# A change to a kernel

A Trainium2 kernel in raw Bass. Each change is traced through the code before it is run; then its result is given, and at the end why.

## The inputs

From the reference program:

~~~python
D_MODEL = 1024
BATCH = 1
SEQ = 128
DEPTH = 1
DEC_BATCH = 1
DEC_SEQ = 256
PAST_LEN = 128
GRID_W = 64
D_CONV = D_MODEL
D_RNN = D_MODEL
N_RNN_HEADS = 8
RNN_HEAD_DIM = D_RNN // N_RNN_HEADS
CONV_MIX_W = 3
CONV_MIX_LEFT = 1
RNN_CONV_W = 4
RNN_CONV_LEFT = 2
RG_C = 8.0
N_GROUPS = 4
EXPERTS_PER_GROUP = 8
N_EXPERTS = N_GROUPS * EXPERTS_PER_GROUP
TOP_K = 2
D_EXPERT = 512
EPS = 1e-6
D_IN = 3 * D_CONV + 2 * D_RNN + 2 * D_MODEL
IN_SPLITS = (D_CONV, 2 * D_CONV, 3 * D_CONV, 3 * D_CONV + D_RNN, 3 * D_CONV + 2 * D_RNN,
             3 * D_CONV + 2 * D_RNN + D_MODEL)
F32 = jnp.float32
kernel_name = 'hybrid_conv_rglru_hmoe_diffusion_step'
~~~

The reference program's inputs, by name, type and shape:

~~~text
x_prompt: float32 [1, 128, 1024]
x_sample: float32 [1, 256, 1024]
state_rnn: float32 [1, 1, 2, 1024]
c: float32 [1, 1024]
c_ctx: float32 [1024]
w_ada: float32 [1, 1024, 6144]
b_ada: float32 [1, 6144]
g_norm1: float32 [1, 1024]
g_norm2: float32 [1, 1024]
w_in: float32 [1, 1024, 7168]
conv_w: float32 [1, 3, 1024]
w_conv_out: float32 [1, 1024, 1024]
rnn_conv_w: float32 [1, 4, 1024]
rnn_conv_b: float32 [1, 1024]
w_gate_a: float32 [1, 2, 8, 128, 128]
b_gate_a: float32 [1, 2, 1024]
w_gate_x: float32 [1, 2, 8, 128, 128]
b_gate_x: float32 [1, 2, 1024]
lam: float32 [1, 2, 1024]
w_rnn_out: float32 [1, 1024, 1024]
w_o: float32 [1, 1024, 1024]
w_router_group: float32 [1, 1024, 4]
b_router_group: float32 [1, 4]
w_router_expert: float32 [1, 1024, 32]
b_router_expert: float32 [1, 32]
w1: float32 [1, 32, 1024, 512]
w3: float32 [1, 32, 1024, 512]
w2: float32 [1, 32, 512, 1024]
g_final: float32 [1024]
~~~

## The kernel

This version passes the check below. Parts that the changes do not touch are left out, as marked.

~~~python
from contextlib import ExitStack
import concourse.bass as bass
from concourse import mybir
F32 = mybir.dt.float32
F32R = mybir.dt.float32r
U32 = mybir.dt.uint32
I32 = mybir.dt.int32
ALU = mybir.AluOpType
ACT = mybir.ActivationFunctionType
AX_X = mybir.AxisListType.X
P = 128
EPS = 1e-6
RG_C = 8.0
GRID_W = 64
def layer_program(nc, x_prompt, x_sample, state_rnn, c, c_ctx, w_ada, b_ada, g_norm1, g_norm2, w_in,
# ... lines 16 to 18 left out
    D = w_o.shape[1]
    NP_TOK = x_prompt.shape[1]
    NS_TOK = x_sample.shape[1]
    T = NP_TOK + NS_TOK
    TT = T // P
    KD = D // P
    NG = w_router_group.shape[2]
    NE = w_router_expert.shape[2]
    EG = NE // NG
    FE = w1.shape[3]
    JF = FE // P
    assert NP_TOK == P and D == 1024 and FE == 512 and NS_TOK % GRID_W == 0
    CW = 512
    CT = CW // P
    SLOTS = 4
    MSLOTS = 6
    SUBS = 3
    QUART = KD * CW // 4
    BANKS = 6
    GAP = 3
    S0 = NP_TOK + GAP
    TG = S0 + NS_TOK
    ROWS = NS_TOK // GRID_W
    CG = 1 + NP_TOK + 1 + ROWS * (GRID_W + 1)
    CAP = 80
    OB = 4
    OC = (T - CAP) // OB
    OT = OB * OC
    assert CAP + OT == T
# ... lines 48 to 54 stand in the diff
    ada_v = w_ada[0].rearrange("(k p) n -> p k n", p=P)
    win_v = w_in[0].rearrange("(k p) n -> p k n", p=P)
    wco_v = w_conv_out[0].rearrange("(k p) n -> p k n", p=P)
    wro_v = w_rnn_out[0].rearrange("(k p) n -> p k n", p=P)
# ... lines 59 to 63 left out
    stream, chunks = [], []
    def add_chunk(kind, half):
        chunks.append((kind, half))
        for m in range(CT):
            stream.append((kind, CT * half + m))
    def add_gates(b):
        for h in (2 * b, 2 * b + 1):
            for d in range(2):
                for x in range(2):
                    stream.append(("gate", h, d, x))
    W_IN = [("xr", 0), 0, ("xr", 1), 1, ("c", 0), ("v", 0), 2, ("g", 0), ("c", 1), 3, ("b", 0), ("v", 1),
# ... lines 75 to 92 stand in the diff
        stream += [("wo", t, 0), ("wo", t, 1)]
        if t >= 1:
            stream += [("h2T", t - 1, 0), ("h2T", t - 1, 1), ("route", t - 1)]
    stream += [("h2T", TT - 1, 0), ("h2T", TT - 1, 1), ("route", TT - 1)]
    stream += [("rank", t) for t in range(TT)] + [("count",), ("list",)]
    N_OF = {s: n for n, s in enumerate(stream)}
    C_OF = {s: n for n, s in enumerate(chunks)}
# ... lines 100 to 102 left out
    with ExitStack() as ctx:
        def sb(name, shape, dt=F32):
            return ctx.enter_context(nc.sbuf_tensor(name, shape, dt))
        def sem(name):
            return ctx.enter_context(nc.semaphore(name))
# ... lines 108 to 122 left out
        h_hl = over("h_hl", "ra", [P, 2, KD, T], F32R)
# ... lines 124 to 127 left out
        hs_hl = over("hs_hl", "gw", [P, 2, KD, T], F32R)
        assert MHL + CHUNK <= sizes["ra"] and 8 * KD * T <= sizes["gw"] + sizes["cp"]
        xcy = over("xcy", "xcy", [P, KD * TG])
# ... lines 131 to 133 left out
        subs = over("subs", "sub", [P, SUBS, 2, QUART], F32R)
        oh = sb("oh", [P, 2 * TT * 2 * NE + TT * NE + TT * 2 * CAP])
        pT = sb("pT", [P, NPAR])
        ident = sb("ident", [P, P])
        ones = sb("ones", [P, P])
        before = sb("before", [P, P])
# ... lines 140 to 149 stand in the diff
        stat = sb("stat", [P, 3, 3, TT])
        wr = sb("wr", [P, KD, NG + NE])
        br = sb("br", [P, NG + NE])
        lg = sb("lg", [P, TT, 8])
        rt = sb("rt", [P, TT, 64])
        rti = sb("rti", [P, TT, 16], U32)
        rank = sb("rank", [P, TT, 2])
        wts = sb("wts", [P, TT, 2])
        slot_f = sb("slot_f", [P, TT, 2])
        slot_u = sb("slot_u", [P, TT, 2], U32)
        main_w = sb("main_w", [P, TT, 2])
        lists = sb("lists", [CAP, NE], U32)
        idx = [sb(f"idx{s}", [CAP, 1], U32) for s in range(2)]
        cmax = sb("cmax", [P, 1])
# ... lines 164 to 169 stand in the diff
        pick = oh[:, 0:n_oh].rearrange("p (t k e) -> p t k e", t=TT, k=2)
        tok_oh = oh[:, n_oh:2 * n_oh].rearrange("p (t k e) -> p t k e", t=TT, k=2)
        both = oh[:, 2 * n_oh:2 * n_oh + TT * NE].rearrange("p (t e) -> p t e", t=TT)
# ... lines 173 to 176 left out
        G1, A2, B2 = mod_sb[:, 0], mod_sb[:, 1], mod_sb[:, 2]
        x_rows = hg[:, :].rearrange("p (t d) -> p t d", t=TT)
        xc = xcy[:, :].rearrange("p (k t) -> p k t", k=KD)
        ya_in = xcy[:, 0:KD * T].rearrange("p (k t) -> p k t", k=KD)
# ... lines 181 to 187 left out
        SA = lru[:, 0:KD * T].rearrange("p (k t) -> p k t", k=KD)
        SB = lru[:, KD * T:2 * KD * T].rearrange("p (k t) -> p k t", k=KD)
        cpad = cp[:, 0:4 * CG].rearrange("p (m t) -> p m t", m=4)
        ycv = cp[:, 4 * CG:].rearrange("p (m t) -> p m t", m=4)
        G2 = cp[:, 0:2 * D].rearrange("p (c d) -> p c d", c=2)
        gfin = cp[:, 2 * D:3 * D]
        gtmp = xrp[:, :, 0:T]
# ... lines 195 to 201 stand in the diff
        h2 = xcy[:, 0:2 * D].rearrange("p (b d) -> p b d", b=2)
        h2T = xcy[:, 2 * D:3 * D].rearrange("p (k t) -> p k t", k=KD)
        row_junk = lru[:, KD * T:KD * T + D]
        xg = xcy[:, 0:2 * D].rearrange("p (b d) -> p b d", b=2)
        y_sb = lru[:, 0:2 * D].rearrange("p (b d) -> p b d", b=2)
        xgT = lru[:, 2 * D:2 * D + 2 * KD * CAP].rearrange("p (b k t) -> p b k t", b=2, k=KD)
# ... lines 208 to 219 left out
        o_rows = ring[:, 1, 0:2 * D].rearrange("p (b d) -> p b d", b=2)
        o_junk = ring[:, 1, 2 * D:3 * D]
        landed = [sem(f"chunk_landed{s}") for s in range(MSLOTS)]
        hi_ready = sem("hi_ready")
# ... lines 224 to 229 stand in the diff
        x_in = sem("x_in")
        x_again = sem("x_rows_again")
        gate_w_in = sem("gate_w_in")
        router_in = sem("router_in")
        consts = sem("consts")
# ... lines 235 to 240 left out
        xs_ready = sem("xs_ready")
# ... lines 242 to 244 left out
        ya_split = sem("ya_split")
        hs_split = sem("hs_split")
# ... lines 247 to 252 left out
        root_done = sem("gate_roots")
        batch_done = sem("scans_done")
        c_ready = sem("c_ready")
# ... lines 256 to 265 stand in the diff
        h2_out = [sem(f"h2_out{t}") for t in range(TT)]
        tops_ready = sem("tops_ready")
        texp_ready = sem("top_exps_ready")
# ... lines 269 to 317 left out
        def wait_tile(eng, name):
            eng.wait_ge(tile_done, N_OF[name] + 1)
        def wait_read(eng, name):
            n = N_OF[name]
            eng.wait_ge(bank_free[n % BANKS], n // BANKS + 1)
        def quarter_of(kind, tile_):
# ... lines 324 to 334 stand in the diff
            if q in VQ:
                eng.wait_ge(lo_v, VQ.index(q) + 1)
            else:
                eng.wait_ge(lo_p, PQ.index(q) + 1)
        def write_lo(eng, q, done):
            src, pair = quarter(q)
            eng.wait_ge(hi_ready, q + 1)
            eng.tensor_tensor(pair[:, 1], src, pair[:, 0].bitcast(F32), ALU.subtract).then_inc(done, 1)
        def wait_chunk(eng, n):
            eng.wait_ge(landed[n % SLOTS], 16 * (n // SLOTS + 1))
        def wait_chunk_used(eng, n):
            if n < NSPLIT:
                wait_split(eng, 4 * n + 3)
            else:
                wait_tile(eng, ("wo", TT - 1, chunks[n][1]))
# ... lines 350 to 357 left out
        def slot_k(n):
            return ring[:, n % SLOTS, :].rearrange("p (k n) -> p k n", k=KD)
# ... lines 360 to 365 left out
        def _(eng):
            for n, (kind, half) in enumerate(chunks):
                if n >= SLOTS:
                    wait_chunk_used(eng, n - SLOTS)
                eng.dma_start(slot_k(n), chunk_src(kind, half)).then_inc(landed[n % SLOTS], 16)
            def load_pair(i, first):
                for s in range(2):
                    for m, (src, used) in enumerate(((w1_v, up_done), (w3_v, gate_done), (w2_v, down_done))):
# ... lines 374 to 376 left out
                        elif q == 2:
                            wait_tile(eng, ("yb", KD - 1))
# ... lines 379 to 382 left out
                        dst = moe_slots[q]
                        if m == 2:
                            dst = dst.rearrange("p (j n) -> p j n", j=JF)
# ... lines 386 to 467 left out
        def _(eng):
            def open_tile(name):
                n = N_OF[name]
                if n >= BANKS:
                    eng.wait_ge(bank_free[n % BANKS], n // BANKS)
                return bank[n % BANKS]
            def transpose_params(j, rows):
                ps = open_tile(("par", j))
                eng.wait_ge(params_in[j], 16 * (7 if j == 0 else 6))
                eng.transpose(ps[:, 0:rows], par_rows[0:rows, j, :], ident[0:rows, 0:rows])\
                    .then_inc(tile_done, 1)
            def transpose_x(k):
                ps = open_tile(("xT", k))
# ... lines 481 to 497 stand in the diff
                    q = quarter_of(kind, CT * half + m)
                    _, pair = quarter(q)
                    wait_split(eng, q)
                    for k in range(KD):
                        if ready is not None and m == 0:
                            eng.wait_ge(ready, k + 1)
                        eng.matmul(ps[:, 0:T], pair[:, 1, k, :], x[:, 0, k, :], start=(k == 0), stop=False)
                        eng.matmul(ps[:, 0:T], pair[:, 0, k, :], x[:, 1, k, :], start=False, stop=False)
                        mm = eng.matmul(ps[:, 0:T], pair[:, 0, k, :], x[:, 0, k, :],
                                        start=False, stop=(k == KD - 1))
                    mm.then_inc(tile_done, 1)
            def gates(b):
                for h in (2 * b, 2 * b + 1):
                    eng.wait_ge(xc_ready, h + 1)
                    for d in range(2):
                        for x in range(2):
                            ps = open_tile(("gate", h, d, x))
                            eng.matmul(ps[:, 0:TG], gw[:, x, d, h, :], xc[:, h, :],
                                       start=True, stop=True).then_inc(tile_done, 1)
            eng.wait_ge(consts, 6)
            transpose_params(0, NPA)
            transpose_params(1, NPAR - NPA)
            eng.wait_ge(xs_ready, TT)
# ... lines 521 to 528 stand in the diff
                        eng.wait_ge(gate_w_in, 64)
# ... lines 530 to 548 stand in the diff
                    n = C_OF[("wo", half)]
                    wait_chunk(eng, n)
                    for k in range(KD):
                        if t == 0 and half == 0:
                            eng.wait_ge(merged_ready, k + 1)
                        mm = eng.matmul(ps[:, :], SA[:, k, t * P:(t + 1) * P], slot_k(n)[:, k, :],
                                        start=(k == 0), stop=(k == KD - 1))
                    mm.then_inc(tile_done, 1)
            def route(t):
                for half in range(2):
# ... lines 559 to 561 left out
                    for m in range(4):
                        k = 4 * half + m
                        mm = eng.transpose(ps[:, m * P:(m + 1) * P], h2[:, t % 2, k * P:(k + 1) * P],
                                           ident[:, :])
                    mm.then_inc(tile_done, 1)
# ... lines 567 to 570 left out
                for k in range(KD):
                    mm = eng.matmul(ps[:, 0:NG + NE], h2T[:, k, :], wr[:, k, :],
                                    start=(k == 0), stop=(k == KD - 1))
                mm.then_inc(tile_done, 1)
# ... lines 575 to 579 left out
            for t in range(TT):
# ... lines 581 to 584 left out
                eng.matmul(ps[:, 0:NE], before[:, :], both[:, t, :], start=(t == 0), stop=True)\
                    .then_inc(tile_done, 1)
            ps = open_tile(("count",))
            for t in range(TT):
                mm = eng.matmul(ps[:, 0:NE], ones[:, :], both[:, t, :], start=(t == 0), stop=(t == TT - 1))
            mm.then_inc(tile_done, 1)
            ps = open_tile(("list",))
            eng.wait_ge(onehots_ready, TT)
            for t in range(TT):
                for k in range(2):
                    mm = eng.matmul(ps[0:CAP, 0:NE], rank_oh[:, t, k, :], tok_oh[:, t, k, :],
# ... lines 596 to 600 left out
            def transpose_rows(e, s, land):
                eng.wait_ge(xg_in[s], land)
                rows = xg[0:CAP, s, :].rearrange("t (p k) -> t k p", k=KD)
                for k in range(KD):
                    b, m = k // 4, k % 4
                    mm = eng.transpose(bank[b][:, m * CAP:(m + 1) * CAP], rows[:, k, :],
                                       ident[0:CAP, 0:CAP])
                mm.then_inc(xg_used, 1)
            def expert(i, s, first, last):
# ... lines 610 to 612 left out
                for m, (b, done) in enumerate(((2, up_done), (3, gate_done))):
# ... lines 614 to 616 left out
                    for j in range(JF):
                        for k in range(KD):
                            mm = eng.matmul(bank[b][:, j * CAP:(j + 1) * CAP],
# ... lines 620 to 631 left out
                for half in range(2):
                    for j in range(JF):
                        mm = eng.matmul(bank[4 + half][0:CAP, :], z[:, s, j * CAP:(j + 1) * CAP],
# ... lines 635 to 647 left out
            with eng.If(most > CAP):
                eng.wait_ge(y_a, NE)
                eng.wait_ge(y_v, NE)
                for b in range(OB):
                    for t in range(TT):
                        for k in range(2):
                            eng.wait_ge(o_onehot, (b * TT + t) * 2 + k + 1)
                            mm = eng.matmul(bank[0][0:OC, b * NE:(b + 1) * NE],
# ... lines 656 to 659 left out
                with eng.Fori(0, NE) as e:
                    eng.wait_ge(o_xg_in, e * (16 * OB) + 16 * OB)
                    for b in range(OB):
                        rows = oxg[0:OC, b, :].rearrange("t (p k) -> t k p", k=KD)
                        eng.wait_ge(o_xgT, e * (2 * OB) + 2 * b + 1)
                        for k in range(KD):
                            mm = eng.transpose(bank[k // 4][:, (k % 4) * OC:(k % 4 + 1) * OC],
                                               rows[:, k, :], ident[0:OC, 0:OC])
                        mm.then_inc(o_trans, 1)
# ... lines 669 to 671 left out
                    for j in range(JF):
                        eng.wait_ge(o_z, e * JF + j + 1)
                        for m in range(2):
                            w = ring[:, m, :].rearrange("p (k n) -> p k n", k=KD)
                            for k in range(KD):
                                mm = eng.matmul(bank[2 + m][:, 0:OT], w[:, k, j * P:(j + 1) * P],
                                                oxgT[:, k, :], start=(k == 0), stop=(k == KD - 1))
                            mm.then_inc(o_prod, 1)
# ... lines 680 to 682 left out
                    for b in range(OB):
                        eng.wait_ge(o_y, e * (2 * OB) + 2 * b + 1)
                        for half in range(2):
                            for j in range(JF):
                                mm = eng.matmul(bank[4 + half][0:OC, :], oz[:, j, b * OC:(b + 1) * OC],
                                                w[:, j, half * 512:(half + 1) * 512],
                                                start=(j == 0), stop=(j == JF - 1))
                        mm.then_inc(o_down, 1)
        @block.scalar
        def _(eng):
            steps = [0]
            def then(ins):
                ins.then_inc(step_a, 1)
                steps[0] += 1
                eng.wait_ge(step_a, steps[0])
            def tile(name):
                n = N_OF[name]
                eng.wait_ge(tile_done, n + 1)
                return bank[n % BANKS], bank_free[n % BANKS]
            fed = [0]
            def feed(last_q):
                while fed[0] <= min(last_q, 4 * NSPLIT - 1):
                    q = fed[0]
                    src, pair = quarter(q)
# ... lines 707 to 715 stand in the diff
                eng.dma_start(dst, src).then_inc(sem_, 16)
            a, b = par_rows[:, 0, :], par_rows[:, 1, :]
            rows_of(a[BADA:48, :], b_ada[0].rearrange("(r p) -> r p", p=P), params_in[0])
# ... lines 719 to 755 left out
            eng.activation(cvec[:, :, :], pT[:, CCTX:CCTX + 2 * KD].rearrange("p (c k) -> p k c", c=2),
                           ACT.Silu).then_inc(cvec_ready, 1)
            eng.wait_ge(cvec_ready, 1)
            eng.activation(cst[:, :, 0:2], cvec[:, :, :], ACT.Copy).then_inc(cvec_ready, 1)
            for k in range(KD):
                ps, free = tile(("xT", k))
# ... lines 762 to 769 stand in the diff
            eng.wait_ge(pads_zero, 2)
            def copy_xr(h):
                ps, free = tile(("xr", h))
                if h >= 2:
                    eng.wait_ge(xc_ready, h - 1)
                eng.activation(xrp[:, h % 2, 2:2 + NP_TOK], ps[:, 0:NP_TOK], ACT.Copy)
# ... lines 776 to 778 left out
            def gate_sigmoids(b):
                if b >= 1:
                    eng.wait_ge(batch_done, b)
                for h in (2 * b, 2 * b + 1):
                    for d in range(2):
                        for x, (dst, bias) in enumerate(((r_b, BGA), (i_b, BGX))):
                            ps, free = tile(("gate", h, d, x))
                            col = bias + d * KD + h
                            eng.activation(dst[:, d, h % 2, :], ps[:, 0:TG], ACT.Sigmoid,
                                           bias=pT[:, col:col + 1]).then_inc(free, 1)
            def gate_exps(b):
                for h in (2 * b, 2 * b + 1):
                    for d in range(2):
                        for x in range(2):
                            n = N_OF[("gate", h, d, x)]
                            eng.wait_ge(bank_free[n % BANKS], n // BANKS + 1)
                if b == 0:
                    eng.wait_ge(rate_ready, 1)
                for h in (2 * b, 2 * b + 1):
                    for d in range(2):
                        col = d * KD + h
                        eng.activation(a_b[:, d, h % 2, :], r_b[:, d, h % 2, :], ACT.Exp,
                                       scale=rate[:, 0, col:col + 1]).then_inc(exp_done, 1)
                for h in (2 * b, 2 * b + 1):
                    for d in range(2):
                        col = d * KD + h
                        eng.activation(r_b[:, d, h % 2, :], r_b[:, d, h % 2, :], ACT.Tanh,
                                       scale=rate[:, 1, col:col + 1]).then_inc(exp_done, 1)
# ... lines 807 to 819 left out
            def gelus(half):
                for m in range(CT):
# ... lines 822 to 827 left out
                    eng.activation(gtmp[:, k % 2, :], ps[:, 0:T], ACT.Gelu_apprx_tanh).then_inc(free, 1)
                    feed_behind("g", k)
            def follow(kind, half):
                for m in range(CT):
                    feed_behind(kind, CT * half + m)
# ... lines 833 to 862 left out
            for kind, dst in (("ma", SA), ("mb", SB)):
                for k in range(KD):
                    ps, free = tile((kind, k))
                    eng.activation(dst[:, k, :], ps[:, 0:T], ACT.Sigmoid).then_inc(free, 1)
                    feed_behind(kind, k)
                    if kind == "mb":
                        eng.wait_ge(hg_ready, KD)
                        eng.activation(hs_hl[:, 0, k, :], hs[:, k, :], ACT.Copy).then_inc(act_hi, 1)
# ... lines 871 to 905 stand in the diff
                    if half == 0 and t >= 1:
                        wait_tile(eng, ("route", t - 1))
                    eng.activation(h2T[:, 4 * half:4 * half + 4, :].rearrange("p k t -> p (k t)"),
                                   ps[:, :], ACT.Copy).then_inc(free, 1)
# ... lines 910 to 930 left out
            def transposed(e, s):
                eng.wait_ge(xg_used, e + 1)
                eng.activation(xgT[:, s, 0:4, :].rearrange("p k t -> p (k t)"), bank[0][:, 0:4 * CAP],
                               ACT.Copy).then_inc(xgT_a, 1)
            def expert_pair(i, first, last):
                for s in range(2):
                    e = i * 2 + s
                    eng.wait_ge(up_done, e + 1)
                    eng.activation(sil, bank[2][:, 0:JF * CAP], ACT.Silu).then_inc(silu_done, 1)
# ... lines 940 to 944 left out
                    eng.activation(y_sb[0:CAP, s, 0:512], bank[4][0:CAP, :], ACT.Copy).then_inc(y_a, 1)
# ... lines 946 to 955 left out
            with eng.If(most > CAP):
                with eng.Fori(0, NE) as e:
# ... lines 958 to 962 left out
                    for j in range(JF):
                        eng.wait_ge(o_prod, e * (2 * JF) + 2 * j + 1)
                        eng.wait_ge(o_z, e * JF + j + 1)
                        eng.activation(osil, bank[2][:, 0:OT], ACT.Silu).then_inc(o_silu, 1)
                    for b in range(OB):
                        eng.wait_ge(o_down, e * OB + b + 1)
                        eng.activation(oy[0:OC, 0:512], bank[4][0:OC, :], ACT.Copy).then_inc(o_y, 1)
# ... lines 970 to 973 left out
            for t in range(TT):
# ... lines 975 to 981 left out
                dst = y_prompt[0] if t == 0 else y_sample[0, (t - 1) * P:t * P, :]
                eng.dma_start(dst, o_rows[:, t % 2, :]).then_inc(out_sent[t], 16)
# ... lines 984 to 987 left out
        def _(eng):
            steps = [0]
            def then(ins):
                ins.then_inc(step_v, 1)
                steps[0] += 1
                eng.wait_ge(step_v, steps[0])
            def tile(name):
                n = N_OF[name]
                eng.wait_ge(tile_done, n + 1)
                return bank[n % BANKS], bank_free[n % BANKS]
            eng.memset(cpad, 0.0).then_inc(pads_zero, 1)
            eng.memset(lg[:, :, :], -3.0e38)
            def mean_square(norm, sl):
                eng.tensor_scalar(stat[:, norm, 1, sl], stat[:, norm, 0, sl], 1.0 / D, EPS,
                                  ALU.mult, ALU.add).then_inc(mean_ready, 1)
# ... lines 1003 to 1006 left out
            for t in range(TT):
                eng.tensor_scalar(xs[:, t, :], x_in_rows[:, t, :], stat[:, 0, 0, t:t + 1], None, ALU.mult)\
                    .then_inc(xs_ready, 1)
            for j, (a, b) in enumerate(((0, NPA), (NPA, NPAR))):
                ps, free = tile(("par", j))
                eng.tensor_copy(pT[:, a:b], ps[:, 0:b - a]).then_inc(free, 1)
# ... lines 1013 to 1018 stand in the diff
            then(eng.tensor_scalar(sp[:, 2, :], sp[:, 1, :], 2.0, None, ALU.add))
            then(eng.reciprocal(sp[:, 3, :], sp[:, 2, :]))
            then(eng.tensor_tensor(sp[:, 2, :], sp[:, 1, :], sp[:, 3, :], ALU.mult))
            then(eng.tensor_tensor(sp[:, 3, :], sp[:, 2, :], sp[:, 2, :], ALU.mult))
            then(eng.tensor_scalar(sp[:, 4, :], sp[:, 3, :], 1.0 / 17, None, ALU.mult))
            for odd in (15, 13, 11, 9, 7, 5, 3):
                then(eng.scalar_tensor_tensor(out=sp[:, 4, :], in0=sp[:, 4, :], scalar=1.0 / odd,
                                              in1=sp[:, 3, :], op0=ALU.add, op1=ALU.mult))
            then(eng.scalar_tensor_tensor(out=sp[:, 4, :], in0=sp[:, 4, :], scalar=1.0,
                                          in1=sp[:, 2, :], op0=ALU.add, op1=ALU.mult))
            then(eng.tensor_scalar(sp[:, 5, :], pT[:, LAM:NPAR], -1.0, 0.0, ALU.mult, ALU.max))
            then(eng.scalar_tensor_tensor(out=sp[:, 5, :], in0=sp[:, 4, :], scalar=2.0,
# ... lines 1031 to 1048 stand in the diff
            then(last)
            for k in range(KD):
                wait_read(eng, ("xT", k))
                for cnd, (a, b) in enumerate(((0, NP_TOK), (NP_TOK, T))):
                    last = eng.tensor_scalar(xTr[:, k, a:b], xTr[:, k, a:b], A1[:, k, cnd:cnd + 1],
                                             mod[:, k, cnd:cnd + 1], ALU.mult, ALU.add)
                last.then_inc(h_whole, 1)
            def split_lo(x_hl, x, k, count, done):
                eng.wait_ge(act_hi, count)
                eng.tensor_tensor(x_hl[:, 1, k, :], x[:, k, :], x_hl[:, 0, k, :].bitcast(F32), ALU.subtract)\
                    .then_inc(done, 1)
# ... lines 1060 to 1062 left out
            def conv_rnn(h):
# ... lines 1064 to 1067 left out
                for tap in range(1, 4):
                    col = RCW + tap * KD + h
# ... lines 1070 to 1075 left out
            def gate_inputs(b):
                for h in (2 * b, 2 * b + 1):
                    for d in range(2):
                        n = N_OF[("gate", h, d, 1)]
                        eng.wait_ge(bank_free[n % BANKS], n // BANKS + 1)
# ... lines 1081 to 1087 left out
            def scans(b):
# ... lines 1089 to 1093 left out
                for hh in range(2):
# ... lines 1095 to 1097 left out
                    last = eng.tensor_tensor_scan(r_b[:, 1, hh, ::-1], a_b[:, 1, hh, ::-1],
# ... lines 1099 to 1106 left out
            def conv_grid(half):
                for m in range(CT):
# ... lines 1109 to 1120 left out
                    dst = ycv[:, m, 0:CG - 2]
                    then(eng.tensor_scalar(dst, src[:, 0:CG - 2], pT[:, CVW + k:CVW + k + 1], None, ALU.mult))
                    for tap in range(1, 3):
                        col = CVW + tap * KD + k
# ... lines 1125 to 1143 left out
            def times_gelu(half):
                for m in range(CT):
                    k = CT * half + m
                    n = N_OF[("g", k)]
                    eng.wait_ge(bank_free[n % BANKS], n // BANKS + 1)
# ... lines 1149 to 1166 left out
            times_b(0)
            conv_grid(1)
            times_b(1)
            times_gelu(1)
# ... lines 1171 to 1204 stand in the diff
                    cols = slice(half * CW, (half + 1) * CW)
                    ps, free = tile(("wo", t, half))
                    eng.tensor_tensor(wo_tmp, ps[:, :], G1[:, cnd, cols], ALU.mult).then_inc(free, 1)
                    eng.wait_ge(free, N_OF[("wo", t, half)] // BANKS + 1)
                    ins = eng.tensor_tensor(x_rows[:, t, cols], x_rows[:, t, cols], wo_tmp, ALU.add)
# ... lines 1210 to 1214 left out
            def norm2(t):
                cnd = 0 if t == 0 else 1
                eng.wait_ge(rms_ready, t + 2)
                then(eng.reciprocal(stat[:, 1, 0, t:t + 1], stat[:, 1, 2, t:t + 1]))
                if t >= 2:
                    eng.wait_ge(h2_out[t - 2], 16)
                    eng.wait_ge(tile_done, N_OF[("h2T", t - 2, 1)] + 1)
# ... lines 1222 to 1226 left out
            def choose(t):
# ... lines 1228 to 1231 left out
                eng.tensor_tensor(le[:, t, :], ps[:, NG:NG + NE], br[:, NG:], ALU.add).then_inc(free, 1)
# ... lines 1233 to 1250 left out
                for k in range(2):
                    last = eng.tensor_scalar(pick[:, t, k, :], iota[:, 0:NE], r[:, 46 + k:47 + k], None,
# ... lines 1253 to 1261 left out
                for k in range(2):
                    last = eng.tensor_scalar(tok_oh[:, t, k, :], pick[:, t, k, :], tok[:, t:t + 1], None,
                                             ALU.mult)
            def place(t):
# ... lines 1266 to 1271 left out
                for k in range(2):
                    last = eng.tensor_scalar(rank_oh[:, t, k, :], iota[:, 0:CAP], rank[:, t, k:k + 1],
                                             None, ALU.is_equal)
                last.then_inc(onehots_ready, 1)
                eng.scalar_tensor_tensor(out=main_w[:, t, :], in0=rank[:, t, :], scalar=float(CAP),
                                         in1=wts[:, t, :], op0=ALU.is_lt, op1=ALU.mult)
                then(eng.tensor_scalar(slot_f[:, t, :], rank[:, t, :], float(CAP - 1), None, ALU.min))
# ... lines 1279 to 1285 stand in the diff
                residual(t)
                norm2(t)
                if t >= 1:
# ... lines 1289 to 1302 left out
            def expert_pair(i, first, last):
                for s in range(2):
# ... lines 1305 to 1307 left out
                    eng.tensor_tensor(z[:, s, :], bank[3][:, 0:JF * CAP], sil, ALU.mult).then_inc(z_ready, 1)
# ... lines 1309 to 1313 left out
                    eng.tensor_copy(y_sb[0:CAP, s, 512:D], bank[5][0:CAP, :]).then_inc(y_v, 1)
            transposed(0, 0)
            expert_pair(0, True, False)
# ... lines 1317 to 1323 stand in the diff
                then(eng.scalar_tensor_tensor(out=y0, in0=y1, scalar=w[:, t, 1:2], in1=y0,
                                              op0=ALU.mult, op1=ALU.add))
                then(eng.tensor_tensor(y0, y0, G2[:, 0 if t == 0 else 1, :], ALU.mult))
                eng.tensor_tensor(x_rows[:, t, :], x_rows[:, t, :], y0, ALU.add).then_inc(done, 1)
            eng.wait_ge(flag_ready, 1)
            most = eng.value_load(flag[0:1, 0:1], min_val=0, max_val=T)
            with eng.If(most > CAP):
# ... lines 1331 to 1348 left out
                with eng.Fori(0, NE) as e:
# ... lines 1350 to 1354 left out
                    for j in range(JF):
                        eng.wait_ge(o_silu, e * JF + j + 1)
                        eng.wait_ge(o_prod, e * (2 * JF) + 2 * j + 2)
                        eng.tensor_tensor(oz[:, j, :], bank[3][:, 0:OT], osil, ALU.mult).then_inc(o_z, 1)
                    for b in range(OB):
                        eng.wait_ge(o_y, e * (2 * OB) + 2 * b + 2)
                        eng.tensor_copy(oy[0:OC, 512:D], bank[5][0:OC, :]).then_inc(o_y, 1)
# ... lines 1362 to 1395 left out
def kernel(**inputs):
# ... lines 1397 to 1402 left out
    for name in _INS:
        a = _np.ascontiguousarray(inputs[name])
        arrays[f"in_{name}"] = a
        args.append(nc.dram_tensor(f"in_{name}", a.shape, _mybir.dt.from_np(a.dtype), kind="ExternalInput").ap())
    d = inputs["c"].shape[1]
    outs = [inputs["x_prompt"].shape, inputs["x_sample"].shape, (inputs["x_prompt"].shape[0], 1, 2, d)]
    for i, shape in enumerate(outs):
        args.append(nc.dram_tensor(f"out_{i}", shape, _mybir.dt.float32, kind="ExternalOutput").ap())
# ... lines 1411 to 1413 left out
~~~

## The check

Each version is built for the chip and then run in the instruction-level simulator with its race detector on. The run must end, and the outputs must be finite and agree with the reference within bounds. A version can fail by a data race, a semaphore race, a deadlock, NaN or inf, wrong values, a read of memory that it has not written, or a refusal by the build. The simulator fills memory that was never written with NaN and refuses most reads of bytes that still belong to an earlier tile.

## Change 1, to the kernel above

~~~diff
--- before.py
+++ after.py
@@ -48,7 +48,6 @@
     BADA, CCTX, CSMP, GN1, GN2, STF, STB = 0, 48, 56, 64, 72, 80, 88
     CVW, RCW, RCB, BGA, BGX, LAM, NPAR = 96, 120, 152, 160, 176, 192, 208
     NPA = 96
-    rowvec = nc.dram_tensor("mod_rows", [8, D], F32).ap()
     h2_dram = nc.dram_tensor("h2_rows", [T, D], F32).ap()
     y_dram = nc.dram_tensor("expert_rows", [NE * CAP, D], F32).ap()
     oy_dram = nc.dram_tensor("overflow_rows", [NE * OT, D], F32).ap()
@@ -75,18 +74,25 @@
             ("b", 1), ("g", 1), ("ma", 0), ("ma", 1), ("mb", 0), ("mb", 1)]
     stream += [("par", 0), ("par", 1)] + [("xT", k) for k in range(KD)]
     for j in range(4):
-        add_chunk("ada", j)
+        chunks.append(("ada", j))
+        stream.append(("adaR", j))
+        if j:
+            stream.append(("adaC", j - 1))
+    stream.append(("adaC", 3))
     for item in W_IN:
         if isinstance(item, int):
             add_gates(item)
         else:
             add_chunk(*item)
+    for kind in ("yb", "ya"):
+        add_chunk(kind, 0)
+        add_chunk(kind, 1)
     for j in range(4, 12):
-        add_chunk("ada", j)
-    add_chunk("ya", 0)
-    stream += [("rows",), ("state",)]
-    for kind, half in (("ya", 1), ("yb", 0), ("yb", 1)):
-        add_chunk(kind, half)
+        chunks.append(("ada", j))
+        stream.append(("adaR", j))
+        if j > 4:
+            stream += [("adaB", j - 1, 0), ("adaB", j - 1, 1)]
+    stream += [("adaB", 11, 0), ("adaB", 11, 1), ("state",)]
     NSPLIT = len(chunks)
     chunks += [("wo", 0), ("wo", 1)]
     for t in range(TT):
@@ -140,10 +146,12 @@
         iota = sb("iota", [P, T])
         tok = sb("tok", [P, TT])
         cvec = sb("cvec", [P, KD, 2])
-        cst = sb("cst", [P, KD, 4], F32R)
-        mod = sb("mod", [P, 6 * KD, 2])
+        cst_all = sb("cst", [P, 4 * KD + P], F32R)
+        selc = sb("selc", [5, 2])
+        selv = sb("selv", [5, 2])
+        selb = sb("selb", [5, 2, P])
+        mod = sb("mod", [P, 2 * KD, 2])
         A1 = sb("A1", [P, KD, 2])
-        rowsrc = sb("rowsrc", [P, 8, KD])
         sp = sb("sp", [P, 6, 16])
         rate = sb("rate", [P, 2, 16])
         stc = sb("stc", [P, 16])
@@ -164,6 +172,7 @@
         flag = sb("flag", [P, 1], I32)
         oidx = [sb(f"oidx{b}", [OC, 1], U32) for b in range(OB)]
         bank = [ctx.enter_context(nc.psum_tensor(f"bank{i}", [P, 512], F32)) for i in range(BANKS)]
+        cst = cst_all[:, 0:4 * KD].rearrange("p (k n) -> p k n", k=KD)
         x_in_rows = xcy[:, 0:TT * D].rearrange("p (t d) -> p t d", t=TT)
         oh_u = oh[:, :].bitcast(U32)
         n_oh = TT * 2 * NE
@@ -195,7 +204,8 @@
         xrp_f = xrp[:, :, :].rearrange("p b t -> p (b t)")
         wo_tmp = xrp_f[:, 0:CW]
         par_rows = xrp_f[:, 0:2 * P].rearrange("p (j n) -> p j n", j=2)
-        rows_sb = xrp_f[0:64, CW:CW + P]
+        ABUF = 4
+        arow = xcy[0:5, 0:ABUF * CW].rearrange("p (s n) -> p s n", s=ABUF)
         st_sb = xrp_f[0:16, CW + P:CW + 2 * P]
         le = xrp_f[:, CW:CW + TT * NE].rearrange("p (t e) -> p t e", t=TT)
         rank_m = xrp_f[:, 0:2 * NE].rearrange("p (k e) -> p k e", k=2)
@@ -224,6 +234,7 @@
         lo_v = sem("lo_by_vector")
         lo_p = sem("lo_by_gpsimd")
         act_hi = sem("activation_hi")
+        ada_quarter = sem("ada_quarter_used")
         tile_done = sem("tile_done")
         bank_free = [sem(f"bank_free{s}") for s in range(BANKS)]
         params_in = [sem("params_a_in"), sem("params_b_in")]
@@ -256,10 +267,10 @@
         conv_done = sem("conv_done")
         hg_ready = sem("hg_ready")
         merged_ready = sem("merged_ready")
-        rowsrc_ready = sem("rowsrc_ready")
-        rows_out = sem("rows_out")
-        bcast_in = sem("bcast_in")
-        g2_in = sem("g2_in")
+        selectors = sem("selectors")
+        arow_bias_in = [sem(f"ada_bias_in{s}") for s in range(ABUF)]
+        gn2_in = sem("g_norm2_in")
+        gfin_in = sem("g_final_in")
         state_out = sem("state_out")
         x1_ready = sem("x1_ready")
         h2_ready = sem("h2_ready")
@@ -324,11 +335,34 @@
             return 4 * C_OF[(kind, tile_ // CT)] + tile_ % CT
         def quarter(q):
             n, m = q // CT, q % CT
-            pair = subs[:, q % SUBS, :, :].rearrange("p x (k n) -> p x k n", k=KD)
-            return slot_k(n)[:, :, m * P:(m + 1) * P], pair
-        def tile_of(q):
+            pair = subs[:, q % SUBS, :, :]
+            if chunks[n][0] == "ada":
+                return slot_k(n)[:, 2 * m:2 * m + 2, :], pair.rearrange("p x (k n) -> p x k n", k=2)
+            return slot_k(n)[:, :, m * P:(m + 1) * P], pair.rearrange("p x (k n) -> p x k n", k=KD)
+        def wait_quarter_used(eng, q):
             kind, half = chunks[q // CT]
-            return (kind, CT * half + q % CT)
+            if kind != "ada":
+                wait_tile(eng, (kind, CT * half + q % CT))
+            elif q % CT == CT - 1:
+                wait_tile(eng, ("adaR", half))
+            else:
+                eng.wait_ge(ada_quarter, (CT - 1) * half + q % CT + 1)
+        def ada_rows_of(eng, j, share):
+            v, cols = j // 2 - 2, slice(j % 2 * CW, (j % 2 + 1) * CW)
+            dst = (G1, B2, A2, G2)[v]
+            scaled = v == 2
+            for cnd in range(2):
+                if share == (1 if scaled else cnd):
+                    ps, free = bank[N_OF[("adaB", j, cnd)] % BANKS], bank_free[N_OF[("adaB", j, cnd)] % BANKS]
+                    wait_tile(eng, ("adaB", j, cnd))
+                    out = dst[:, cnd, cols]
+                    if scaled:
+                        eng.scalar_tensor_tensor(out=out, in0=ps[:, :], scalar=1.0, in1=out,
+                                                 op0=ALU.add, op1=ALU.mult).then_inc(free, 1)
+                    elif share == 0:
+                        eng.activation(out, ps[:, :], ACT.Copy).then_inc(free, 1)
+                    else:
+                        eng.tensor_copy(out, ps[:, :]).then_inc(free, 1)
         VQ = [q for q in range(4 * NSPLIT) if chunks[q // CT][0] == "ada"]
         PQ = [q for q in range(4 * NSPLIT) if chunks[q // CT][0] != "ada"]
         def wait_split(eng, q):
@@ -481,17 +515,33 @@
                 for t in range(TT):
                     mm = eng.transpose(ps[:, t * P:(t + 1) * P], xs[:, t, k * P:(k + 1) * P], ident[:, :])
                 mm.then_inc(tile_done, 1)
-            def ada(j):
+            def ada_rows(j):
+                ps = open_tile(("adaR", j))
                 for m in range(CT):
-                    ps = open_tile(("ada", CT * j + m))
-                    q = quarter_of("ada", CT * j + m)
+                    q = 4 * C_OF[("ada", j)] + m
                     _, pair = quarter(q)
                     wait_split(eng, q)
-                    for k in range(KD):
-                        eng.matmul(ps[:, 0:4], pair[:, 1, k, :], cst[:, k, :], start=(k == 0), stop=False)
-                        mm = eng.matmul(ps[:, 0:4], pair[:, 0, k, :], cst[:, k, :],
-                                        start=False, stop=(k == KD - 1))
-                    mm.then_inc(tile_done, 1)
+                    for kk in range(2):
+                        k = 2 * m + kk
+                        c4 = cst_all[:, 4 * k:4 * k + P]
+                        eng.matmul(ps[:, :], c4, pair[:, 1, kk, :], start=(k == 0), stop=False)
+                        mm = eng.matmul(ps[:, :], c4, pair[:, 0, kk, :], start=False, stop=(k == KD - 1))
+                    mm.then_inc(tile_done if m == CT - 1 else ada_quarter, 1)
+            def ada_columns(j):
+                ps = open_tile(("adaC", j))
+                wait_read(eng, ("adaR", j))
+                for m in range(CT):
+                    mm = eng.matmul(ps[:, 2 * m:2 * m + 2], arow[0:4, j % ABUF, m * P:(m + 1) * P],
+                                    selc[0:4, :], start=True, stop=True)
+                mm.then_inc(tile_done, 1)
+            def ada_spread(j):
+                for cnd in range(2):
+                    ps = open_tile(("adaB", j, cnd))
+                    if cnd == 0:
+                        wait_read(eng, ("adaR", j))
+                        eng.wait_ge(arow_bias_in[j % ABUF], 16 * (j // ABUF))
+                    eng.matmul(ps[:, :], selb[:, cnd, :], arow[:, j % ABUF, :], start=True, stop=True)\
+                        .then_inc(tile_done, 1)
             def project(kind, half, x, ready=None):
                 for m in range(CT):
                     ps = open_tile((kind, CT * half + m))
@@ -521,8 +571,12 @@
             for k in range(KD):
                 transpose_x(k)
             eng.wait_ge(cvec_ready, 3)
+            eng.wait_ge(selectors, 4)
             for j in range(4):
-                ada(j)
+                ada_rows(j)
+                if j:
+                    ada_columns(j - 1)
+            ada_columns(3)
             for n, item in enumerate(W_IN):
                 if isinstance(item, int):
                     if item == 0:
@@ -530,19 +584,18 @@
                     gates(item)
                 else:
                     project(item[0], item[1], h_hl, h_ready if n == 0 else None)
+            project("yb", 0, hs_hl, hs_split)
+            project("yb", 1, hs_hl)
+            project("ya", 0, h_hl, ya_split)
+            project("ya", 1, h_hl)
             for j in range(4, 12):
-                ada(j)
-            project("ya", 0, h_hl, ya_split)
-            ps = open_tile(("rows",))
-            eng.wait_ge(rowsrc_ready, 1)
-            eng.transpose(ps[0:64, 0:P], rowsrc[:, :, :].rearrange("p v k -> p (v k)"), ident[:, :])\
-                .then_inc(tile_done, 1)
+                ada_rows(j)
+                if j > 4:
+                    ada_spread(j - 1)
+            ada_spread(11)
             ps = open_tile(("state",))
             eng.wait_ge(batch_done, 4)
             eng.transpose(ps[0:16, 0:P], stc[:, :], ident[:, :]).then_inc(tile_done, 1)
-            project("ya", 1, h_hl)
-            project("yb", 0, hs_hl, hs_split)
-            project("yb", 1, hs_hl)
             def out_rows(t):
                 for half in range(2):
                     ps = open_tile(("wo", t, half))
@@ -707,9 +760,22 @@
                     if q % 4 == 0:
                         wait_chunk(eng, q // 4)
                     if q >= SUBS:
-                        wait_tile(eng, tile_of(q - SUBS))
+                        wait_quarter_used(eng, q - SUBS)
                     eng.activation(pair[:, 0], src, ACT.Copy).then_inc(hi_ready, 1)
                     fed[0] += 1
+            def ada_copies(j):
+                for m in range(CT):
+                    feed(4 * C_OF[("ada", j)] + m + SUBS)
+                ps, free = tile(("adaR", j))
+                if j < 4:
+                    eng.wait_ge(xs_ready, TT)
+                else:
+                    if j >= 2 * ABUF:
+                        wait_tile(eng, ("adaB", j - ABUF, 1))
+                    eng.dma_start(arow[4:5, j % ABUF, :], b_ada[0:1, j * CW:(j + 1) * CW])\
+                        .then_inc(arow_bias_in[j % ABUF], 16)
+                eng.activation(arow[0:4, j % ABUF, :], ps[0:4, :], ACT.Copy)\
+                    .then_inc(free, 1)
             def feed_behind(kind, k):
                 feed(quarter_of(kind, k) + SUBS)
             def rows_of(dst, src, sem_):
@@ -762,8 +828,8 @@
                 eng.activation(xTr[:, k, :], ps[:, 0:T], ACT.Copy).then_inc(free, 1)
                 if k == 3:
                     feed(2)
-            for p in range(4 * CT):
-                feed_behind("ada", p)
+            for j in range(4):
+                ada_copies(j)
             for k in range(KD):
                 eng.wait_ge(h_whole, k + 1)
                 eng.activation(h_hl[:, 0, k, :], xTr[:, k, :], ACT.Copy).then_inc(act_hi, 1)
@@ -871,35 +937,27 @@
             eng.wait_ge(hs_split, KD)
             rows_of(x_rows[:, 0, :], x_prompt[0], x_again)
             rows_of(x_rows[:, 1:TT, :], x_sample[0].rearrange("(t p) d -> p t d", p=P), x_again)
-            for p in range(4 * CT, 12 * CT):
-                feed_behind("ada", p)
-                k = (p - 4 * CT) // 2
-                if p % 2 == 1 and k < KD:
-                    wait_read(eng, ("b", k))
-                    wait_tile(eng, ("mb", KD - 1))
-                    eng.activation(h_hl[:, 0, k, :], ya_in[:, k, :], ACT.Copy).then_inc(act_hi, 1)
+            for k in range(KD):
+                feed_behind("yb", k)
+                if k == 2:
+                    for kk in range(KD):
+                        wait_read(eng, ("b", kk))
+                        eng.activation(h_hl[:, 0, kk, :], ya_in[:, kk, :], ACT.Copy).then_inc(act_hi, 1)
             follow("ya", 0)
-            ps, free = tile(("rows",))
-            eng.activation(rows_sb, ps[0:64, 0:P], ACT.Copy).then_inc(free, 1)
-            wait_read(eng, ("rows",))
-            eng.dma_start(rowvec.rearrange("v (k p) -> (v k) p", p=P), rows_sb).then_inc(rows_out, 16)
+            follow("ya", 1)
+            for cnd in range(2):
+                eng.dma_start(A2[:, cnd, :], g_norm2[0].partition_broadcast(P)).then_inc(gn2_in, 16)
+            eng.dma_start(gfin, g_final.partition_broadcast(P)).then_inc(gfin_in, 16)
+            for j in range(4, 12):
+                ada_copies(j)
+                if j > 4:
+                    ada_rows_of(eng, j - 1, 0)
+            ada_rows_of(eng, 11, 0)
             ps, free = tile(("state",))
             eng.activation(st_sb, ps[0:16, 0:P], ACT.Copy).then_inc(free, 1)
             wait_read(eng, ("state",))
             eng.dma_start(state_new[0, 0].rearrange("d (k p) -> (d k) p", p=P), st_sb)\
                 .then_inc(state_out, 16)
-            def spread(v, dst, sem_):
-                for cnd in range(2):
-                    eng.dma_start(dst[:, cnd, :], rowvec[2 * v + cnd].partition_broadcast(P)).then_inc(sem_, 16)
-            follow("ya", 1)
-            eng.wait_ge(rows_out, 16)
-            for v, dst in enumerate((G1, A2, B2)):
-                spread(v, dst, bcast_in)
-            follow("yb", 0)
-            follow("yb", 1)
-            wait_tile(eng, ("yb", KD - 1))
-            spread(3, G2, g2_in)
-            eng.dma_start(gfin, g_final.partition_broadcast(P)).then_inc(g2_in, 16)
             def route_copies(t):
                 for half in range(2):
                     ps, free = tile(("h2T", t, half))
@@ -1013,6 +1071,8 @@
                 wait_read(eng, ("par", j))
             eng.memset(xrp[:, :, :], 0.0).then_inc(pads_zero, 1)
             eng.wait_ge(cvec_ready, 2)
+            eng.wait_ge(consts, 2)
+            eng.tensor_scalar(cst_all[:, 4 * KD:], ones[:, :], 0.0, None, ALU.mult)
             eng.tensor_tensor(cst[:, :, 2:4], cvec[:, :, :], cst[:, :, 0:2].bitcast(F32), ALU.subtract)\
                 .then_inc(cvec_ready, 1)
             eng.wait_ge(lam_exp, 1)
@@ -1031,18 +1091,32 @@
                                           in1=sp[:, 5, :], op0=ALU.mult, op1=ALU.add))
             eng.tensor_scalar(rate[:, 0, :], sp[:, 5, :], -RG_C, None, ALU.mult)
             eng.tensor_scalar(rate[:, 1, :], sp[:, 5, :], RG_C, None, ALU.mult).then_inc(rate_ready, 1)
-            def ada(p):
-                ps, free = tile(("ada", p))
-                then(eng.tensor_scalar(mod[:, p, :], ps[:, 0:2], pT[:, BADA + p:BADA + p + 1], None, ALU.add))
-                eng.tensor_tensor(mod[:, p, :], ps[:, 2:4], mod[:, p, :], ALU.add).then_inc(free, 1)
-                q = quarter_of("ada", p) + SUBS
-                if q in VQ:
-                    write_lo(eng, q, lo_v)
-            for p in range(SUBS):
-                write_lo(eng, quarter_of("ada", p), lo_v)
-            for p in range(4 * CT):
-                ada(p)
-            wait_read(eng, ("ada", 4 * CT - 1))
+            eng.wait_ge(consts, 6)
+            eng.tensor_tensor(selc[:, :], ident[0:5, 0:2], ident[0:5, 2:4], ALU.add).then_inc(selectors, 1)
+            eng.wait_ge(selectors, 1)
+            eng.tensor_scalar(selv[:, :], selc[:, :], ident[0:5, 4:5], None, ALU.add).then_inc(selectors, 1)
+            eng.wait_ge(selectors, 2)
+            for cnd in range(2):
+                eng.tensor_scalar(selb[:, cnd, :], ones[0:5, :], selv[:, cnd:cnd + 1], None, ALU.mult)\
+                    .then_inc(selectors, 1)
+            def ada_lo(j, ms):
+                for m in ms:
+                    write_lo(eng, 4 * C_OF[("ada", j)] + m, lo_v)
+            def ada_columns(j):
+                ps, free = tile(("adaC", j))
+                bias = pT[:, BADA + CT * j:BADA + CT * (j + 1)]
+                for cnd in range(2):
+                    last = eng.tensor_tensor(
+                        mod[:, CT * j:CT * (j + 1), cnd],
+                        ps[:, 0:2 * CT].rearrange("p (m c) -> p m c", c=2)[:, :, cnd], bias, ALU.add)
+                last.then_inc(free, 1)
+            for j in range(4):
+                ada_lo(j, range(CT))
+                if j:
+                    ada_columns(j - 1)
+            ada_columns(3)
+            for j in range(4):
+                wait_read(eng, ("adaC", j))
             for cnd in range(2):
                 last = eng.scalar_tensor_tensor(out=A1[:, :, cnd], in0=mod[:, KD:2 * KD, cnd], scalar=1.0,
                                                 in1=pT[:, GN1:GN1 + KD], op0=ALU.add, op1=ALU.mult)
@@ -1171,34 +1245,26 @@
             for k in range(KD):
                 eng.wait_ge(hg_ready, k + 1)
                 split_lo(hs_hl, hs, k, KD + k + 1, hs_split)
-            for p in range(4 * CT, 4 * CT + SUBS):
-                write_lo(eng, quarter_of("ada", p), lo_v)
-            for p in range(4 * CT, 12 * CT):
-                ada(p)
-                k = (p - 4 * CT) // 2
-                if p % 2 == 1 and k < KD:
-                    split_lo(h_hl, ya_in, k, 2 * KD + k + 1, ya_split)
-            wait_read(eng, ("ada", 12 * CT - 1))
-            for cnd in range(2):
-                for v, col in ((0, 2), (2, 3), (3, 5)):
-                    eng.tensor_copy(rowsrc[:, 2 * v + cnd, :], mod[:, col * KD:(col + 1) * KD, cnd])
-                last = eng.scalar_tensor_tensor(out=rowsrc[:, 2 + cnd, :], in0=mod[:, 4 * KD:5 * KD, cnd],
-                                                scalar=1.0, in1=pT[:, GN2:GN2 + KD],
-                                                op0=ALU.add, op1=ALU.mult)
-            last.then_inc(rowsrc_ready, 1)
+            for k in range(KD):
+                ps, free = tile(("yb", k))
+                wait_read(eng, ("mb", k))
+                eng.tensor_tensor(SB[:, k, :], ps[:, 0:T], SB[:, k, :], ALU.mult).then_inc(free, 1)
+                if k == 2:
+                    for kk in range(KD):
+                        split_lo(h_hl, ya_in, kk, 2 * KD + kk + 1, ya_split)
             for k in range(KD):
                 ps, free = tile(("ya", k))
-                n = N_OF[("ma", k)]
-                eng.wait_ge(bank_free[n % BANKS], n // BANKS + 1)
+                wait_read(eng, ("ma", k))
                 eng.tensor_tensor(SA[:, k, :], ps[:, 0:T], SA[:, k, :], ALU.mult).then_inc(free, 1)
-            for k in range(KD):
-                ps, free = tile(("yb", k))
-                n = N_OF[("mb", k)]
-                eng.wait_ge(bank_free[n % BANKS], n // BANKS + 1)
-                eng.tensor_tensor(SB[:, k, :], ps[:, 0:T], SB[:, k, :], ALU.mult).then_inc(free, 1)
-                n = N_OF[("yb", k)]
-                eng.wait_ge(free, n // BANKS + 1)
+                wait_read(eng, ("ya", k))
+                wait_read(eng, ("yb", k))
                 eng.tensor_tensor(SA[:, k, :], SA[:, k, :], SB[:, k, :], ALU.add).then_inc(merged_ready, 1)
+            eng.wait_ge(gn2_in, 32)
+            for j in range(4, 12):
+                ada_lo(j, range(CT))
+                if j > 4:
+                    ada_rows_of(eng, j - 1, 1)
+            ada_rows_of(eng, 11, 1)
             def residual(t):
                 cnd = 0 if t == 0 else 1
                 for half in range(2):
@@ -1279,7 +1345,9 @@
                 then(eng.scalar_tensor_tensor(out=slot_f[:, t, :], in0=rt[:, t, 46:48], scalar=float(CAP),
                                               in1=slot_f[:, t, :], op0=ALU.mult, op1=ALU.add))
                 eng.tensor_copy(slot_u[:, t, :], slot_f[:, t, :]).then_inc(slots_ready, 1)
-            eng.wait_ge(bcast_in, 16 * 6)
+            for j in range(4, 12):
+                for cnd in range(2):
+                    wait_read(eng, ("adaB", j, cnd))
             eng.wait_ge(x_again, 32)
             eng.wait_ge(consts, 6)
             for t in range(TT):
@@ -1317,7 +1385,7 @@
             with eng.Fori(1, PAIRS - 1) as i:
                 expert_pair(i, False, False)
             expert_pair(PAIRS - 1, False, True)
-            eng.wait_ge(g2_in, 16 * 3)
+            eng.wait_ge(gfin_in, 16)
             def add_experts(t, w, done, then):
                 y0, y1 = yg[:, t % 2, 0, :], yg[:, t % 2, 1, :]
                 then(eng.tensor_scalar(y0, y0, w[:, t, 0:1], None, ALU.mult))
~~~

### Trace

1. The hunks in order:
   - `rowvec` is dropped.
   - The stream gains `adaR`, `adaC` and `adaB` tiles. Chunk order becomes yb, ya, ada 4..11.
   - `cst_all` [P,160] and `selc`/`selv`/`selb` are added, and `mod` shrinks to 16 columns.
   - `arow` is xcy[0:5, 0:2048].
   - Semaphores `ada_quarter`, `selectors`, `arow_bias_in`, `gn2_in` and `gfin_in` are added.
   - `quarter` gets a K-split for ada. `wait_quarter_used` and `ada_rows_of` are added.
   - PE gets `ada_rows`, `ada_columns` and `ada_spread`. Scalar gets `ada_copies`.
   - Vector gets the zero tail, selectors, lo parts, A2, and new yb/ya merging.

2. Stream against PE order. The first phase of the stream is R0, R1, C0, R2, C1, R3, C2, C3, and PE calls the same. The second is R4, R5, B4(0), B4(1), R6, and so on to R11, B10, B11, state; PE agrees. yb precedes ya in both. NSPLIT stays 4+14+4+8 = 30, so wo keeps chunks 30 and 31 in ring slots 2 and 3.

3. Quarter shapes. `slot_k(n)[:, 2 * m:2 * m + 2, :]` holds 2*512 = 1024 elements, and QUART = 8*512/4 = 1024. At m=3, kk=1, k=7, so all eight K tiles appear once. start holds only at k=0 with the lo part, stop only at k=7 with the hi part. The output is 512 fp32, one bank.

4. Is the 128-wide stationary slice fully written? For k=7 it covers columns 28..155 of 160. Scalar writes 0:2 of each group of four, Vector writes 2:4, and the new `tensor_scalar` writes 32:160. That last write precedes the `cvec_ready` increment on Vector's strict FIFO, and PE waits for 3. Columns past the first four fill output rows from 4 upward, which nobody reads. The wait `consts, 2` assumes that `ones` is among the first two constants; the deciding GpSimd lines are left out.

5. Selectors. selc row 0 is (1,0), row 1 (0,1), row 2 (1,0), row 3 (0,1), row 4 (0,0). Rows 0,1 of arow carry c hi, and rows 2,3 carry c lo, so hi and lo add per condition. selv adds ident column 4 and gives row 4 as (1,1), the bias row. Increments are 1+1+2 = 4, which PE waits for. Reads of selc and selv are each preceded by a semaphore wait.

6. Do `adaC` starts clear useful data? Four matmuls write columns 2m:2m+2, each with start and stop. The Trainium skill's PSUM page says first_mm clears bits and not data, and none of them accumulates later. Vector reads [P,4] per condition and adds pT columns BADA+4j. mod reaches column 15, which A1 and xTr need. `wait_read` on every adaC precedes A1.

7. Can the quarter waits stall? Feeding q=3 waits for q=0: `ada_quarter` >= 1. Feeding q=7 waits for q=4: 3*1+0+1 = 4, which is PE's fourth increment. For j=11, m=2 the value is 36, the final total of 12*3. The last quarter of a chunk waits for adaR instead. Vector writes lo for chunk j before it waits on adaC(j-1), so PE can finish R(j) and reach C(j-1). Scalar copies R(j-1) before it feeds the remainder of chunk j. No cycle.

8. Bank release. R is freed by Scalar and C by Vector. B at share 0 with cnd 0 is freed by Scalar, and share 1 with cnd 1 by Vector. For j=8,9 both are freed by Vector. One increment per tile. In the second phase R(j+1) reopens the bank of R(j-1), which Scalar has already copied. Increments on one bank are chained by `open_tile`, so no wait can be met by the wrong one.

9. arow in xcy, phase 1. x_in_rows is read by Vector for xs, and Scalar waits `xs_ready` = TT before overwriting. xc is written later by Vector, after it has consumed adaC3. Closed.

10. arow in xcy, phase 2. ya_in lies there. The first bias DMA follows `tile(("adaR", 4))`. PE reaches that only after project ya, which waited all eight `ya_split`; those splits follow Scalar's ya_in reads through `act_hi`. Slot reuse at j=8 waits for adaB(4,1). Bias waits are 16 for j=4..7 and 32 for j=8..11, and each slot has its own semaphore, as the DMA page wants. h2 reuses these bytes after Vector's `wait_read` of every adaB.

11. Is h_hl overwritten while mb still reads it? The explicit mb wait is gone. Feeding yb3 at k=0 waits for tile yb0, and PE finishes in order, so mb is complete before the copies at k=2. Vector waits for tile yb2 too. Scalar hands over `act_hi` 17..24 and Vector asks 2*8+kk+1. yb5 is already fed, so nothing circles.

12. Destinations. v maps 4,5 to G1, 6,7 to B2, 8,9 to A2 and 10,11 to G2, equal to the old columns 2, 3, 4, 5. A2 receives g_norm2, Vector waits 32, then forms (1+scale)*g with one PSUM input. `follow("ya", 1)` waits for tile ya7, after which h_hl, hs_hl and ycv are all dead, so gfin and G2 in cp are safe. Vector does all ya products before it waits on `gn2_in`; those products free the banks for ya7, so no deadlock.

13. SA and SB. yb is multiplied first, after `wait_read` of mb. The final add waits for both ya and yb. All `merged_ready` increments come before the ada work, and PE uses them for wo afterwards.

14. Expert prefetch on sync: `elif q == 2: wait_tile(eng, ("yb", KD - 1))` now denotes an earlier point. Does it still protect its slot? Before `load_pair`, sync passed chunk 31's wait on chunk 27 (ada 9). That wait means ya is complete, so h_hl and hs_hl are dead. It does not cover subs or ring slots 0 and 1, which ada 10 and 11 still use. If moe slot 2 were in subs, a race would follow. gw holds 2*2*8*128 = 4096 elements, exactly one chunk, and hs_hl there dies at yb7, which fits the wait. The definition of `moe_slots` and the remaining waits are left out, so this stays open without a finding.

15. Space. cst grows by 512 B, the selectors by about 1 KiB. mod loses 32*2*4 = 256 B and rowsrc 256 B. Net growth is near 1.1 KiB per partition, with no new PSUM.

16. No printed line yields a fault. The riskiest new access is Scalar's and the bias DMA's write of arow over ya_in, closed by `ya_split` through tile adaR4. The residual risk is the prefetch wait of step 14, whose slot is not printed. The forecast is a pass.

Verdict before the run: it passes the check (chance of passing: 66 in 100).

### Result

The version passed the check.

## Why change 1 passed

A near version deadlocked:

~~~text
DeadlockException: Deadlock detected!
simulate(): machine quiescent with 29 timeline(s) still parked — deadlock:
  core 0 I-218: parked on SemWait { wait: SyncWait { sync_type: semaphore, id: 106, ant_name: Some("hi_ready"), wait_mode: sem_ge_imm, wait_value: Some(20), wait_reg: None }, receive_overhead_ns: 35 }
  core 0 I-3940: parked on SemWait { wait: SyncWait { sync_type: semaphore, id: 134, ant_name: Some("h_before_split"), wait_mode: sem_ge_imm, wait_value: Some(1), wait_reg: None }, receive_overhead_ns: 8 }
[cut]
~~~

From that version to this one:

~~~diff
--- before.py
+++ after.py
@@ -269,5 +269,4 @@
         merged_ready = sem("merged_ready")
         selectors = sem("selectors")
-        arow_ready = sem("ada_rows_ready")
         arow_bias_in = [sem(f"ada_bias_in{s}") for s in range(ABUF)]
         gn2_in = sem("g_norm2_in")
@@ -531,5 +530,5 @@
             def ada_columns(j):
                 ps = open_tile(("adaC", j))
-                eng.wait_ge(arow_ready, j + 1)
+                wait_read(eng, ("adaR", j))
                 for m in range(CT):
                     mm = eng.matmul(ps[:, 2 * m:2 * m + 2], arow[0:4, j % ABUF, m * P:(m + 1) * P],
@@ -540,5 +539,5 @@
                     ps = open_tile(("adaB", j, cnd))
                     if cnd == 0:
-                        eng.wait_ge(arow_ready, j + 1)
+                        wait_read(eng, ("adaR", j))
                         eng.wait_ge(arow_bias_in[j % ABUF], 16 * (j // ABUF))
                     eng.matmul(ps[:, :], selb[:, cnd, :], arow[:, j % ABUF, :], start=True, stop=True)\
@@ -777,5 +776,5 @@
                         .then_inc(arow_bias_in[j % ABUF], 16)
                 eng.activation(arow[0:4, j % ABUF, :], ps[0:4, :], ACT.Copy)\
-                    .then_inc(arow_ready, 1)
+                    .then_inc(free, 1)
             def feed_behind(kind, k):
                 feed(quarter_of(kind, k) + SUBS)
~~~

The easiest break is bank accounting. `open_tile` takes tile n only when `bank_free[n % BANKS]` has reached `n // BANKS`, so every tile must release its bank exactly once. The arow copy now ends in `.then_inc(free, 1)`. The same count serves `wait_read(eng, ("adaR", j))`, so one increment both releases the bank and publishes arow.

The near version incremented `arow_ready` there, so no adaR tile released its bank. The stream puts adaR 0 at n = 10, bank 4, and adaC 2 at n = 16, also bank 4. Opening adaC 2 needs `bank_free[4]` >= 2, but only tile 4 (xT 2) incremented it. By the code PE stops there. Vector then waits for adaC 2 and never reaches A1 or `h_whole`.

The message fits. The wait on "h_before_split" for 1 is likely Scalar's `eng.wait_ge(h_whole, k + 1)` at k = 0; that semaphore's definition is left out. `ada_copies(3)` feeds up to q = 12 + 3 + 3 = 18, leaving `hi_ready` at 19. The wait for 20 is likely the lo writer of q = 19. PE's own entry is not among the printed lines. The deciding rule, one release per opened tile, comes from the kernel's code.

The trace in hindsight. The forecast was right. Step 8 decided it with "R is freed by Scalar" and "One increment per tile", though it never ran the first-phase reuse, adaR 0 to adaC 2 on bank 4.

Step 8 is false in "In the second phase R(j+1) reopens the bank of R(j-1)" for j = 5: adaR 4's bank is reopened by adaB(5, 1), six tiles later. From adaR 5 on the words hold. Step 15's "near 1.1 KiB" is, by the tensors' sizes alone, 512 + 1040 - 256 - 256 = 1040 B, or 1.02 KiB.

Steps 4 and 14 rested on left-out lines: the order of the `consts` increments and `moe_slots`. The pass shows that neither fails in the simulator's run; for the chip that is not run.

To carry over. When a change adds tiles to a numbered bank rotation, or moves the increment on a tile's evacuating copy, check that each opened tile still increments its own bank's free semaphore once, and compute the first reuse of each such bank.
